# A change to a kernel

A Trainium2 kernel in raw Bass. Each change is traced through the code before it is run; then its result is given, and at the end why.

## The inputs

From the reference program:

~~~python
D_MODEL = 2048
BATCH = 1
SEQ = 256
DEPTH = 1
CHUNK = 64
MEM_LEN = 256
MIX = D_MODEL
EPS = 1e-6
NEG = -1e30
MLA_HEADS = 6
MLA_NOPE = 128
MLA_ROPE = 64
MLA_V = 128
MLA_Q_RANK = 512
MLA_KV_RANK = 256
ROPE_THETA = 10000.0
Q_BLOCK = 128
SSM_INNER = 768
SSM_HEAD_DIM = 64
SSM_HEADS = SSM_INNER // SSM_HEAD_DIM
SSM_GROUPS = 2
SSM_STATE = 128
SSM_CONV = 4
SSM_CONV_DIM = SSM_INNER + 2 * SSM_GROUPS * SSM_STATE
SWA_HEADS = 8
SWA_KV_HEADS = 2
SWA_HEAD_DIM = 64
SWA_WINDOW = 128
SWA_WINDOW_CHUNKS = SWA_WINDOW // CHUNK
X_HEADS = 4
X_HEAD_DIM = 128
D_FF = 5632
FFN_CONV = 3
MLA_COLS = MLA_Q_RANK + MLA_KV_RANK + MLA_ROPE
SSM_COLS = SSM_INNER + SSM_CONV_DIM + SSM_HEADS
SWA_COLS = (SWA_HEADS + 2 * SWA_KV_HEADS) * SWA_HEAD_DIM
IN_COLS = MLA_COLS + SSM_COLS + SWA_COLS
OUT_COLS = MLA_HEADS * MLA_V + SSM_INNER + SWA_HEADS * SWA_HEAD_DIM
kernel_name = "hybrid_mla_ssd_swa_stream_encoder"
~~~

The reference program's inputs, by name, type and shape:

~~~text
x: float32 [1, 256, 2048]
mem: float32 [1, 256, 2048]
positions: int32 [1, 256]
norm_mix: float32 [1, 2048]
w_in: float32 [1, 2048, 3660]
mla_q_norm: float32 [1, 512]
mla_w_uq: float32 [1, 512, 1152]
mla_kv_norm: float32 [1, 256]
mla_w_ukv: float32 [1, 256, 1536]
mla_out_norm: float32 [1, 768]
ssm_conv_w: float32 [1, 4, 1280]
ssm_conv_b: float32 [1, 1280]
ssm_dt_bias: float32 [1, 12]
ssm_a_log: float32 [1, 12]
ssm_d: float32 [1, 12]
ssm_norm: float32 [1, 768]
swa_sinks: float32 [1, 8]
swa_out_norm: float32 [1, 512]
w_out: float32 [1, 2048, 2048]
norm_cross: float32 [1, 2048]
norm_mem: float32 [1, 2048]
cross_wq: float32 [1, 2048, 512]
cross_wkv: float32 [1, 2048, 1024]
cross_wo: float32 [1, 512, 2048]
norm_ffn: float32 [1, 2048]
ffn_w_up: float32 [1, 2048, 11264]
ffn_conv_w: float32 [1, 3, 11264]
ffn_conv_b: float32 [1, 11264]
ffn_w_down: float32 [1, 5632, 2048]
norm_final: float32 [2048]
~~~

## The kernel

This version passes the check below. Parts that the changes do not touch are left out, as marked.

~~~python
from contextlib import ExitStack
import numpy as np
import concourse.bass as bass
from concourse import mybir
F32, F32R, I32 = mybir.dt.float32, mybir.dt.float32r, mybir.dt.int32
ALU, ACT, AX = mybir.AluOpType, mybir.ActivationFunctionType, mybir.AxisListType
P = 128
T = 256
TT = T // P
D = 2048
KD = D // P
M = 256
EPS = 1e-6
NEG = -1e30
FF = 5632
FT = FF // P
# ... lines 17 to 23 left out
N_XK, N_XV, N_CQ, N_KRDT, N_XBC, N_QKV, N_ZA, N_U, N_ZB, N_OUT, N_WQ, N_WO, N_FFN = 0, 4, 8, 14, 15, 25, 31, 34, 38, 41, 57, 61, 65
GROUP = 12
GROUPS = FT // 4
# ... lines 27 to 31 left out
V_FB = V_FW + 3 * 2 * FT
V_MEM = V_FB + 2 * FT
V_ALL = V_MEM + 16
C_ID, C_ONE, C_MLA, C_SWA, C_CAUSAL, C_INV, C_SGN = 0, 128, 256, 640, 1024, 1408, 1409
C_ALL = 1410
A_SWA, A_MLA, A_X = 0, SWA_H, SWA_H + MLA_H
def constant_table():
# ... lines 39 to 51 left out
    c[:, C_SGN] = np.where(q % 64 < 32, -1.0, 1.0)
# ... lines 53 to 62 left out
        self.sem, self.n = sem, 0
# ... lines 64 to 66 left out
    def mark(self, ins, signal):
        ins.then_inc(signal.sem, 1)
        signal.n = signal.n + 1
        self.last = signal
    def settle(self):
        self.eng.wait_ge(self.last.sem, self.last.n)
def encoder(nc, x, mem, positions, norm_mix, w_in, mla_q_norm, mla_w_uq, mla_kv_norm, mla_w_ukv, mla_out_norm,
            ssm_conv_w, ssm_conv_b, ssm_dt_bias, ssm_a_log, ssm_d, ssm_norm, swa_sinks, swa_out_norm, w_out,
            norm_cross, norm_mem, cross_wq, cross_wkv, cross_wo, norm_ffn, ffn_w_up, ffn_conv_w, ffn_conv_b,
            ffn_w_down, norm_final, table, out):
    ctx = ExitStack()
    with ctx:
# ... lines 79 to 81 left out
        def S(name):
            if name not in signals:
                signals[name] = Signal(ctx.enter_context(nc.semaphore(name)))
            return signals[name]
# ... lines 86 to 92 left out
        tab = sb("tab", [P, C_ALL])
# ... lines 94 to 96 left out
        bank = [ctx.enter_context(nc.psum_tensor(f"bank{i}", [P, 512], F32)) for i in range(8)]
        ident, ones = tab[:, C_ID:C_ID + P], tab[:, C_ONE:C_ONE + P]
# ... lines 99 to 108 left out
        cosT, sinT = at(2048, T), at(2304, T)
# ... lines 110 to 135 left out
        mems, xs, junk = at(2560, TT, D), at(6656, TT, D), at(10752, D)
        vrows = at(12800, 6, P)
        posi = at(13568, T)
        ang, kk, kl, tmp4 = at(13824, T), at(14080, T), at(14336, T), at(14592, T)
        mem_rows = at(14848, P)
        junk_v = at(15104, D)
        mem_diag, x_diag = at(17152, TT, P), at(17408, TT, P)
        mem_scale = at(17664, T)
        hres = at(2048 + 14000, TT, D)
        hwork = at(6144, TT, D)
        hjunk = at(2048, 4, 512)
        q_x = at(4096, X_H, T)
        craw, cacc = at(10240, 4, T), at(11264, 4, T)
        sil, prod = at(12288, T), at(12544, T)
        gfin = at(13568, D)
        s_ss, s_var, s_std, s_r, s_t = 0, 2, 4, 6, 8
        s_dcol, s_sink, s_nsink = 10, 16, 24
        s_cols = 32
        s_dall = 96
        stat = sb("stat", [P, 2, 8])
        mem_r = sb("mem_r", [P, TT])
        parts = sb("parts", [P, TT, 4])
        row12 = sb("row12", [SSM_H, 4])
        assert arena.shape[1] >= 18176 + 768 + 256
        block = ctx.enter_context(nc.Block())
        def tail(t):
            return {0: (0, P), 1: (P, T)}[t]
        @block.sync
        def _(sp):
            def raw_free(n):
                sp.wait_ge(S("lo_ready").sem, n - RING + 1)
            def load(n, src, shape, slot=None, off=0):
                slot = n % RING if slot is None else slot
                size = int(np.prod(shape))
                dst = raw[:, slot, off:off + size]
                if len(shape) == 2:
                    dst = dst.rearrange("p (a b) -> p a b", b=shape[1])
                    sp.dma_start(dst, src).then_inc(S(f"raw_landed{slot}").sem, 16)
                else:
                    dst = dst.rearrange("p (a b c) -> p a b c", b=shape[1], c=shape[2])
                    sp.dma_start(dst, src).then_inc(S(f"raw_landed{slot}").sem, 16)
            def rows(w):
                return w[0].rearrange("(k p) c -> p k c", p=P)
            for q in range(4):
                sp.dma_start(mems[:, :, q * 512:(q + 1) * 512],
                             mem[0].rearrange("(t p) d -> p t d", p=P)[:, :, q * 512:(q + 1) * 512]).then_inc(S(f"mem_landed{q}").sem, 16)
            load(0, rows(cross_wkv)[:, :, 0:P], (KD, P))
# ... lines 183 to 188 stand in the diff
            sp.dma_start(posi.bitcast(I32), positions[0].partition_broadcast(P)).then_inc(S("pos_landed").sem, 16)
            sp.dma_start(small[:, s_dall:s_dall + SSM_H], ssm_d[0].partition_broadcast(P)).then_inc(S("params_landed").sem, 16)
            sp.dma_start(small[:, s_sink:s_sink + SWA_H], swa_sinks[0].partition_broadcast(P)).then_inc(S("params_landed").sem, 16)
            sp.dma_start(row12[:, 0:1], ssm_dt_bias.rearrange("l h -> h l")).then_inc(S("params_landed").sem, 16)
            sp.dma_start(row12[:, 1:2], ssm_a_log.rearrange("l h -> h l")).then_inc(S("params_landed").sem, 16)
            raw_free(3)
            load(3, rows(cross_wkv)[:, :, 3 * P:4 * P], (KD, P))
            for g in range(4):
                raw_free(N_XV + g)
                load(N_XV + g, rows(cross_wkv)[:, 4 * g:4 * g + 4, 512:1024], (4, 512))
            def load_columns(first, count, w, col):
                v = rows(w)
                with sp.Fori(0, count // RING) as i:
                    for s in range(RING):
                        n = first + s
                        sp.wait_ge(S("lo_ready").sem, i * RING + (n - RING + 1))
                        load(n, v[:, :, bass.ds(i * (RING * P) + (col + s * P), P)], (KD, P))
                for s in range(count // RING * RING, count):
                    raw_free(first + s)
                    load(first + s, v[:, :, col + s * P:col + (s + 1) * P], (KD, P))
            load_columns(N_CQ, 6, w_in, 0)
            raw_free(N_KRDT)
            slot = raw[:, N_KRDT % RING, :].rearrange("p (k c) -> p k c", c=P)
            for lo_, hi_, col in ((0, ROPE, COL_KR), (ROPE, ROPE + SSM_H, COL_DT)):
                sp.dma_start(slot[:, :, lo_:hi_], rows(w_in)[:, :, col:col + hi_ - lo_]).then_inc(
                    S(f"raw_landed{N_KRDT % RING}").sem, 16)
            load_columns(N_XBC, 10, w_in, COL_XBC)
            load_columns(N_QKV, 6, w_in, COL_Q)
            load_columns(N_ZA, 3, w_in, COL_Z)
            uq = mla_w_uq[0].rearrange("(k p) (h e) -> p k h e", p=P, e=NOPE + ROPE)
            ukv = mla_w_ukv[0].rearrange("(k p) (h e) -> p k h e", p=P, e=NOPE + VD)
            def load4(n, parts):
                raw_free(n)
                off = 0
                for src, k, h, e in parts:
                    dst = raw[:, n % RING, off:off + k * h * e].rearrange("p (k h e) -> p k h e", h=h, e=e)
                    for kt in range(k):
                        sp.dma_start(dst[:, kt], src[:, kt]).then_inc(S(f"raw_landed{n % RING}").sem, 16)
                    off += k * h * e
            load4(N_U, [(uq[:, :, 0:4, 0:NOPE], 4, 4, NOPE)])
            load4(N_U + 1, [(uq[:, :, 4:6, 0:NOPE], 4, 2, NOPE), (uq[:, :, 0:4, NOPE:], 4, 4, ROPE)])
            load4(N_U + 2, [(uq[:, :, 4:6, NOPE:], 4, 2, ROPE), (ukv[:, :, :, 0:NOPE], 2, 6, NOPE)])
            load4(N_U + 3, [(ukv[:, :, :, NOPE:], 2, 6, VD)])
            load_columns(N_ZB, 3, w_in, COL_Z + 3 * P)
            n = N_OUT
# ... lines 234 to 238 left out
            sp.wait_ge(S("out_done").sem, A_X)
            for t in range(TT):
                sp.dma_start(hres[:, t, :], x[0, t * P:(t + 1) * P, :]).then_inc(S("residual_landed").sem, 16)
# ... lines 242 to 247 left out
            sp.wait_ge(S("mix_added").sem, 8)
            sp.dma_start(gfin[:, :], norm_final.partition_broadcast(P)).then_inc(S("gfin_landed").sem, 16)
            with sp.Fori(0, GROUPS) as i:
                for c in range(GROUP):
                    n = N_FFN + c
                    sp.wait_ge(S("lo_ready").sem, i * GROUP + (n - RING + 1))
# ... lines 254 to 259 left out
            for cb in range(4):
                for t in range(TT):
                    sp.wait_ge(S(f"out_ready{t}").sem, cb + 1)
                    sp.dma_start(out[0, t * P:(t + 1) * P, cb * 512:(cb + 1) * 512],
                                 hwork[:, t, cb * 512:(cb + 1) * 512]).then_inc(S("out_stored").sem, 16)
            sp.wait_ge(S("out_stored").sem, 16 * TT * 4)
# ... lines 266 to 268 left out
        def _(act):
            a = Engine(act)
            def split(n, i=None, per=GROUP):
                act.wait_ge(S(f"raw_landed{n % RING}").sem, landed_at(n, i, per))
                if i is not None or n >= RING:
                    before = products(n - RING)
                    act.wait_ge(S("products_done").sem, before if i is None else i * per + before)
                a.mark(act.copy(hi[:, n % RING, :], raw[:, n % RING, :]), S("hi_ready"))
            def token_root(name):
                act.wait_ge(S(f"{name}_var").sem, 1)
                a.mark(act.activation(small[:, s_std:s_std + 2], small[:, s_var:s_var + 2], ACT.Sqrt), S(f"{name}_std"))
            def block_squares(name, added, base):
# ... lines 281 to 287 left out
                token_root(name)
# ... lines 289 to 299 left out
            def feature_hi(name, src, n, dst_h, g_col):
                act.wait_ge(S(f"{name}_scaled").sem, 1)
                for k in range(n):
                    a.mark(act.activation(dst_h[:, k, :], src[:, k, :], ACT.Copy,
                                          scale=vecs[:, g_col + k:g_col + k + 1]), S(f"{name}_hi"))
            def attend_exp(j):
                act.wait_ge(S("negmax_ready").sem, j + 1)
                st = stat[:, j % 2, :]
                if j < A_MLA:
                    for t in range(TT):
                        act.activation(st[:, 4 + t:5 + t], small[:, s_sink + j:s_sink + j + 1], ACT.Exp, bias=st[:, t:t + 1])
                for t in range(TT):
                    c0, c1 = span(j, t)
                    ins = act.activation(ssb[:, j % 2, c0:c1], ssb[:, j % 2, c0:c1], ACT.Exp,
                                         bias=st[:, t:t + 1], accum_out=st[:, 2 + t:3 + t])
                a.mark(ins, S("exp_done"))
            def attend_turned(j):
                act.wait_ge(S("probsT_done").sem, j + 1)
                if j >= 2:
                    act.wait_ge(S("out_done").sem, j - 1)
                w = 512 if j >= A_X else 384
                a.mark(act.copy(pts[:, j % 2, 0:w], bank[5 + j % 2][:, 0:w]), S("probsT_copied"))
            def attend_out(pair):
                act.wait_ge(S("out_done").sem, 2 * pair + 2)
                if pair < A_MLA // 2:
                    ins = act.copy(o_swa[:, pair, :], bank[7][:, 0:T])
                elif pair < A_X // 2:
                    k = 2 * pair - A_MLA
                    ins = act.copy(o_mla[:, k:k + 2, :], bank[7][:, :].rearrange("p (a b) -> p a b", b=T))
                else:
                    k = 2 * pair - A_X
                    ins = act.copy(ch[:, k:k + 2, :], bank[7][:, :].rearrange("p (a b) -> p a b", b=T))
                a.mark(ins, S("out_copied"))
            def wait_product(n):
                act.wait_ge(S("products_done").sem, products(n))
            def take(n, b, dst):
                wait_product(n)
                a.mark(act.copy(dst, bank[b][:, 0:T]), S("tile_taken"))
            act.dma_start(tab[:, 0:2 * P], table[:, 0:2 * P]).then_inc(S("consts_landed").sem, 16)
            act.dma_start(mem_rows[0:16, :], norm_mem.rearrange("l (r c) -> (l r) c", c=P)).then_inc(S("consts_landed").sem, 16)
            act.wait_ge(S("vecs_turned").sem, 1)
            a.mark(act.copy(vecs[:, V_MEM:V_ALL], bank[7][:, V_MEM:V_ALL]), S("vecs_ready"))
            a.settle()
            for g in range(4):
                token_hi("mem", g, V_MEM, g)
# ... lines 345 to 376 stand in the diff
                    for g in (2 * (n - N_XV) - 2, 2 * (n - N_XV) - 1):
# ... lines 378 to 383 stand in the diff
            for n in range(N_CQ, N_CQ + 6):
                split(n + 2)
                take(n, n % 3, cq_raw[:, n - N_CQ, :])
            split(N_KRDT + 2)
            wait_product(N_KRDT)
            b = bank[N_KRDT % 3]
            a.mark(act.copy(krT[0:64, :], b[0:64, 0:T]), S("kr_parts"))
            a.mark(act.copy(krT[64:128, :], b[0:64, 0:T]), S("kr_parts"))
            a.mark(act.copy(dt_rows[0:SSM_H, 0, :], b[64:64 + SSM_H, 0:T]), S("tile_taken"))
            squares("cq", cq_raw[:, 0:4, :], sq_cq, 4)
            squares("ckv", cq_raw[:, 4:6, :], sq_ckv, 2)
            def conv_first(n):
                c = n - N_XBC
                wait_product(n)
                if c >= RING:
                    act.wait_ge(S("xbc_ready").sem, c - RING + 1)
                a.mark(act.activation(convacc[:, n % RING, :], bank[n % 3][:, 0:T], ACT.Identity,
                                      scale=vecs[:, V_CW + 30 + c:V_CW + 31 + c], bias=vecs[:, V_CB + c:V_CB + c + 1]), S("conv_first"))
                a.mark(act.copy(convraw[:, n % RING, :], bank[n % 3][:, 0:T]), S("tile_taken"))
            def conv_silu(n):
                c = n - N_XBC
                act.wait_ge(S("conv_done").sem, c + 1)
                a.mark(act.activation(xbcT[:, c, :], convacc[:, n % RING, :], ACT.Silu), S("xbc_ready"))
            def take_x_tok(b):
                act.wait_ge(S("xbc_turned").sem, b + 1)
                for k in range(2):
                    a.mark(act.copy(x_tok[:, :, (2 * b + k) * P:(2 * b + k + 1) * P],
                                    bank[3 + b][:, k * T:(k + 1) * T].rearrange("p (t c) -> p t c", c=P)), S("x_tok_ready"))
            for n in range(N_XBC, N_XBC + 10):
                split(n + 2)
                if n == 16:
                    act.wait_ge(S("dt_abs").sem, 1)
                    a.mark(act.activation(dt_rows[0:SSM_H, 2, :], dt_rows[0:SSM_H, 2, :], ACT.Exp), S("dt_exp"))
                    a.mark(act.activation(row12[:, 2:3], row12[:, 1:2], ACT.Exp), S("a_exp"))
                if n == 18:
                    act.wait_ge(S("dt_w").sem, 1)
                    a.mark(act.activation(dt_rows[0:SSM_H, 3, :], dt_rows[0:SSM_H, 3, :], ACT.Ln), S("dt_ln"))
                if n == 22:
                    root("cq", rtmp_a)
                    root("ckv", rtmp_b)
                if n == 24:
                    feature_hi("cq", cq_raw, 4, ch, V_CQ)
                if n in (22, 23, 24):
                    take_x_tok(n - 22)
                conv_first(n)
                if n > N_XBC:
                    conv_silu(n - 1)
            for n in range(N_QKV, N_QKV + 6):
                split(n + 2)
# ... lines 433 to 444 left out
            def pair_step(n):
# ... lines 446 to 449 left out
                split(n + 2)
# ... lines 451 to 463 left out
            for n in range(N_ZA, N_OUT + 1):
                if n >= N_PAIR:
                    pair_step(n)
                else:
                    split(n + 2)
# ... lines 469 to 489 left out
            split(44)
# ... lines 491 to 493 left out
            split(45)
            feature_hi("ssm", yT, 6, uh[:, 6:12, :], V_SSM)
            for n in range(44, N_OUT + 16):
                split(n + 2)
# ... lines 498 to 500 left out
            for n in range(N_WQ, N_WQ + 4):
                split(n + 2)
# ... lines 503 to 515 left out
            for n in range(N_WO, N_WO + 4):
                split(n + 2)
# ... lines 518 to 520 left out
            def ffn_group(i, last=False):
# ... lines 522 to 526 left out
                for c in range(GROUP):
# ... lines 528 to 530 left out
                    if not (last and c >= GROUP - 2):
                        split(n + 2, i, GROUP)
                    if c < 8:
# ... lines 534 to 536 left out
                        tile = at_turn(v * FT + k, 4)
                        a.mark(act.activation(cacc[:, s, :], bank[c % 2][:, 0:T], ACT.Identity,
                                              scale=vecs[:, bass.ds(tile + (V_FW + 2 * 2 * FT), 1)],
# ... lines 540 to 556 left out
        def _(dve):
            d = Engine(dve)
            step = S("vector_step")
            def go(ins, signal=None):
                d.mark(ins, signal or step)
                d.settle()
            def split(n, i=None, per=GROUP):
                v = n + 1
                dve.wait_ge(S("hi_ready").sem, v if i is None else i * per + v)
                if i is not None or n >= RING:
                    before = products(n - RING)
                    dve.wait_ge(S("products_done").sem, before if i is None else i * per + before)
                d.mark(dve.tensor_tensor(lo[:, n % RING, :], raw[:, n % RING, :], hi[:, n % RING, :].bitcast(F32), ALU.subtract),
                       S("lo_ready"))
# ... lines 571 to 588 left out
            def tile_squares(name, src):
                go(dve.tensor_tensor_reduce(junk_v, src[:, 1, :], src[:, 1, :], 1.0, 0.0, ALU.mult, ALU.add,
                                            small[:, s_ss + 1:s_ss + 2]))
                dve.wait_ge(S(f"{name}_ss").sem, 1)
# ... lines 593 to 604 left out
            def feature_var(name, b, tmp, dim):
                dve.wait_ge(S(f"{name}_ss").sem, 1)
                go(dve.tensor_scalar(tmp[:, 0, :], bank[b][:, 0:T], 1.0 / dim, EPS, ALU.mult, ALU.add), S(f"{name}_var"))
            def feature_scale(name, src, n, tmp):
                dve.wait_ge(S(f"{name}_std").sem, 1)
                go(dve.reciprocal(tmp[:, 1, :], tmp[:, 1, :]))
                newton(tmp[:, 1, :], tmp[:, 0, :], tmp[:, 2, :])
                go(dve.tensor_tensor(src, src, tmp[:, 1, :].unsqueeze(1).to_broadcast([P, n, T]), ALU.mult), S(f"{name}_scaled"))
            def feature_lo(name, src, n, dst_h, dst_l, g_col):
                dve.wait_ge(S(f"{name}_hi").sem, n)
                for k in range(n):
                    d.mark(dve.scalar_tensor_tensor(out=dst_l[:, k, :], in0=src[:, k, :], scalar=vecs[:, g_col + k:g_col + k + 1],
                                                    in1=dst_h[:, k, :].bitcast(F32), op0=ALU.mult, op1=ALU.subtract), S(f"{name}_lo"))
            def attend_mask(j):
                b, s, st = bank[3 + j % 2], ssb[:, j % 2, :], stat[:, j % 2, :]
                w = 512 if j >= A_X else 384
                dve.wait_ge(S("scores_done").sem, j + 1)
                if j >= 2:
                    dve.wait_ge(S("probsT_done").sem, j - 1)
                if j < A_X:
                    col, scale = (C_SWA, SWA_D ** -0.5) if j < A_MLA else (C_MLA, (NOPE + ROPE) ** -0.5)
                    go(dve.scalar_tensor_tensor(out=s[:, 0:w], in0=b[:, 0:w], scalar=scale, in1=tab[:, col:col + w],
                                                op0=ALU.mult, op1=ALU.add), S("scores_taken"))
                else:
                    go(dve.tensor_scalar(s[:, 0:w], b[:, 0:w], X_D ** -0.5, None, ALU.mult), S("scores_taken"))
                for t in range(TT):
                    c0, c1 = span(j, t)
                    ins = dve.tensor_reduce(st[:, t:t + 1], s[:, c0:c1], AX.X, ALU.max, negate=True)
                    d.mark(ins, S("negmax_ready") if j >= A_MLA and t == 1 else step)
                if j < A_MLA:
                    d.settle()
                    d.mark(dve.tensor_scalar(st[:, 0:2], st[:, 0:2], small[:, s_nsink + j:s_nsink + j + 1], None, ALU.min), S("negmax_ready"))
            def attend_norm(j):
                s, st = ssb[:, j % 2, :], stat[:, j % 2, :]
                dve.wait_ge(S("exp_done").sem, j + 1)
                if j < A_MLA:
                    go(dve.tensor_tensor(st[:, 2:4], st[:, 2:4], st[:, 4:6], ALU.add))
                go(dve.reciprocal(st[:, 6:8], st[:, 2:4]))
                for t in range(TT):
                    c0, c1 = span(j, t)
                    ins = dve.tensor_scalar(s[:, c0:c1], s[:, c0:c1], st[:, 6 + t:7 + t], None, ALU.mult)
                    d.mark(ins, S("probs_ready") if t == 1 else step)
            dve.wait_ge(S("vecs_ready").sem, 1)
            for g in range(4):
                token_lo("mem", g, V_MEM, g)
# ... lines 650 to 660 stand in the diff
            go(dve.tensor_copy(mem_scale, bank[4][:, 0:T]))
            def take_key(n):
# ... lines 663 to 675 stand in the diff
            go(dve.tensor_scalar(ang, ang, tab[:, C_INV:C_INV + 1], None, ALU.mult))
            magic = 1.5 * 2.0 ** 23
            go(dve.tensor_scalar(kk, ang, float(1 / (2 * np.pi)), magic, ALU.mult, ALU.add))
            go(dve.tensor_scalar(kk, kk, -magic, None, ALU.add))
            go(dve.tensor_scalar(kl, kk, magic * 2.0 ** 12, None, ALU.add))
            go(dve.tensor_scalar(kl, kl, -magic * 2.0 ** 12, None, ALU.add))
            go(dve.tensor_tensor(kk, kk, kl, ALU.subtract))
            rest = 2 * np.pi
            for _ in range(4):
                e = 2.0 ** (np.floor(np.log2(rest)) - 10)
                part = float(np.floor(rest / e) * e)
                rest -= part
                go(dve.scalar_tensor_tensor(out=ang, in0=kl, scalar=-part, in1=ang, op0=ALU.mult, op1=ALU.add))
                go(dve.scalar_tensor_tensor(out=ang, in0=kk, scalar=-part, in1=ang, op0=ALU.mult, op1=ALU.add))
            lim = 3.1415925
            go(dve.tensor_scalar(kk, ang, lim, -lim, ALU.min, ALU.max), S("angles_ready"))
# ... lines 692 to 708 stand in the diff
            for t in range(TT):
                d.mark(dve.tensor_scalar(vx[:, t, :], bank[4 + t][:, :], mem_r[:, t:t + 1], None, ALU.mult), S("vx_ready"))
            dve.wait_ge(S("params_landed").sem, 16 * 4)
            for half in range(2):
                rows_ = slice(64 * half, 64 * half + 64)
                go(dve.tensor_copy(small[rows_, s_dcol:s_dcol + 6],
                                   small[rows_, s_dall:s_dall + SSM_H].rearrange("p (t s) -> p t s", s=2)[:, :, half]))
            go(dve.tensor_scalar(small[:, s_nsink:s_nsink + SWA_H], small[:, s_sink:s_sink + SWA_H], -1.0, None, ALU.mult))
            for n in range(N_CQ, N_CQ + 6):
                split(n + 2)
            split(N_KRDT + 2)
            def conv_rest(n):
                c = n - N_XBC
                dve.wait_ge(S("tile_taken").sem, TAKEN_XBC + c + 1)
                s = n % RING
                for k in (1, 2, 3):
                    col = V_CW + 10 * (3 - k) + c
                    go(dve.scalar_tensor_tensor(out=convacc[:, s, k:T], in0=convraw[:, s, 0:T - k], scalar=vecs[:, col:col + 1],
                                                in1=convacc[:, s, k:T], op0=ALU.mult, op1=ALU.add),
                       S("conv_done") if k == 3 else None)
            H = slice(0, SSM_H)
            r0, r1, r2, r3 = (dt_rows[H, k, :] for k in range(4))
            for n in range(N_XBC, N_XBC + 10):
                split(n + 2)
                if n == 15:
                    dve.wait_ge(S("tile_taken").sem, TAKEN_XBC)
                    go(dve.tensor_scalar(r0, r0, row12[:, 0:1], None, ALU.add))
                    go(dve.tensor_scalar(r2, r0, -1.0, None, ALU.mult))
                    go(dve.tensor_tensor(r2, r2, r0, ALU.min), S("dt_abs"))
                    go(dve.tensor_scalar(r0, r0, 0.0, None, ALU.max))
                if n == 17:
                    dve.wait_ge(S("dt_exp").sem, 1)
                    go(dve.tensor_scalar(r3, r2, 1.0, None, ALU.add))
                    go(dve.tensor_scalar(r1, r3, -1.0, None, ALU.add), S("dt_w"))
                    go(dve.tensor_scalar(acum[H, :], r1, 0.0, None, ALU.is_equal))
                    go(dve.tensor_tensor(r1, r1, acum[H, :], ALU.add))
                    go(dve.reciprocal(r1, r1))
                if n == 19:
                    dve.wait_ge(S("dt_ln").sem, 1)
                    go(dve.tensor_tensor(r3, r3, acum[H, :], ALU.add))
                    go(dve.tensor_tensor(r3, r3, r1, ALU.mult))
                    go(dve.tensor_tensor(r3, r3, r2, ALU.mult))
                    go(dve.tensor_tensor(r0, r0, r3, ALU.add))
                if n == 20:
                    dve.wait_ge(S("a_exp").sem, 1)
                    go(dve.tensor_scalar(r1, r0, row12[:, 2:3], -1.0, ALU.mult, ALU.mult))
                    for t in range(TT):
                        go(dve.tensor_tensor_scan(acum[H, t * P:(t + 1) * P], tab[H, C_ONE:C_ONE + P], r1[:, t * P:(t + 1) * P], 0.0,
# ... lines 757 to 770 left out
            split(N_QKV + 2)
            feature_lo("cq", cq_raw, 4, ch, cl, V_CQ)
            split(N_QKV + 3)
            for g in range(2):
                dve.wait_ge(S("cb_done").sem, g + 1)
                go(dve.tensor_tensor(cbm[:, g, :], bank[3 + g][:, 0:384], tab[:, C_CAUSAL:C_CAUSAL + 384], ALU.mult), S("cb_masked"))
# ... lines 777 to 798 left out
            def rotate(tile):
# ... lines 800 to 802 left out
                go(dve.tensor_tensor(rot, rot, sinT, ALU.mult))
                go(dve.tensor_tensor(tile, tile, cosT, ALU.mult))
# ... lines 805 to 809 left out
            for n in range(N_SSD, N_OUT + 1):
# ... lines 811 to 831 left out
                split(n + 2)
# ... lines 833 to 849 left out
            split(44)
# ... lines 851 to 853 left out
            split(45)
            feature_scale("ssm", yT, 6, rtmp_a)
            feature_lo("ssm", yT, 6, uh[:, 6:12, :], ul[:, 6:12, :], V_SSM)
            for n in range(44, N_OUT + 16):
                split(n + 2)
# ... lines 859 to 872 left out
            for n in range(N_WQ, N_WQ + 4):
                split(n + 2)
# ... lines 875 to 889 left out
            for n in range(N_WO, N_WO + 4):
                split(n + 2)
# ... lines 892 to 901 left out
            def ffn_group(i, last=False):
                def at_turn(v, per):
                    return i * per + v
                for c in range(GROUP):
# ... lines 906 to 908 left out
                    if not (last and c >= GROUP - 2):
                        split(n + 2, i, GROUP)
                    if c < 8:
                        s, v, k = c % 4, c % 2, c // 2
                        dve.wait_ge(S("fconv_raw").sem, at_turn(c + 3, 8))
                        for tap in (1, 2):
                            col = at_turn(v * FT + k + (V_FW + (2 - tap) * 2 * FT), 4)
# ... lines 916 to 953 left out
        def _(pe):
# ... lines 955 to 1025 left out
                    pairs = [(q_x[:, h, :], kxT[:, h, :])]
                for t in range(TT):
                    c0, c1 = span(j, t)
                    for m, (q, k) in enumerate(pairs):
                        last = pe.matmul(b[:, c0:c1], q[:, t * P:(t + 1) * P], k[:, 0:c1 - c0], start=(m == 0), stop=(m == len(pairs) - 1))
                last.then_inc(S("scores_done").sem, 1)
            def turn_probs(j):
                pe.wait_ge(S("probs_ready").sem, j + 1)
                if j >= 2:
                    pe.wait_ge(S("probsT_copied").sem, j - 1)
                blocks = [(0, 0), (P, P), (2 * P, 2 * P)] if j < A_X else [(0, 0), (T, P), (P, T), (T + P, T + P)]
                for src, dst in blocks:
                    last = pe.transpose(bank[5 + j % 2][:, dst:dst + P], ssb[:, j % 2, src:src + P], ident)
                last.then_inc(S("probsT_done").sem, 1)
            def head_out(j):
                pe.wait_ge(S("probsT_copied").sem, j + 1)
                if j >= 2 and j % 2 == 0:
                    pe.wait_ge(S("out_copied").sem, j // 2)
                if j == A_X + 2:
                    pe.wait_ge(S("cross_lo").sem, 1)
                if j < A_X:
                    parts_ = [(0, 0, P, 0, True, True), (0, P, T, P, True, False), (1, P, T, 2 * P, False, True)]
                else:
                    parts_ = [(0, 0, T, 0, True, False), (1, 0, T, T, False, True)]
                for kt, q0, q1, c, start, stop in parts_:
                    if j < A_MLA:
                        r, g = 64 * (j % 2), j // 4
                        v, o = v_tok[:, kt, 64 * g:64 * g + 64], bank[7][r:r + 64, q0:q1]
                    else:
                        h = j - A_MLA if j < A_X else j - A_X
                        v, o = (vm if j < A_X else vx)[:, kt, h * P:(h + 1) * P], bank[7][:, T * (j % 2) + q0:T * (j % 2) + q1]
                    last = pe.matmul(o, v, pts[:, j % 2, c:c + q1 - q0], start=start, stop=stop)
                last.then_inc(S("out_done").sem, 1)
            def both(f, pair):
                f(2 * pair)
                f(2 * pair + 1)
            pe.wait_ge(S("consts_landed").sem, 32)
            pe.transpose(bank[7][:, V_MEM:V_ALL], mem_rows[0:16, :], tab[0:16, C_ID:C_ID + 16]).then_inc(S("vecs_turned").sem, 1)
            for g in range(8):
                pe.wait_ge(S(f"mem_landed{g // 2}").sem, 16)
                if g == 7:
                    pe.wait_ge(S("vecs_ready").sem, 1)
                turn_group("mem", mems, g, g)
            for n in range(N_XK, N_XK + 4):
                ready(n)
# ... lines 1071 to 1077 stand in the diff
                    last.then_inc(S("vecs_turned").sem, 1)
                if n == 1:
                    spread_scale("mem", mem_diag, 4)
            for n in range(N_XV, N_XV + 4):
                ready(n)
# ... lines 1083 to 1092 stand in the diff
            for n in range(N_CQ, N_CQ + 6):
                ready(n)
                if n >= N_CQ + 3:
                    pe.wait_ge(S("tile_taken").sem, n - N_CQ - 2)
                tile_product(n, n % 3, lo_signal=with_lo)
                with_lo = None
            ready(N_KRDT)
            pe.wait_ge(S("tile_taken").sem, 4)
            tile_product(N_KRDT, N_KRDT % 3, ROPE + SSM_H)
            def w_in_tile(n, mid=None):
                ready(n)
                pe.wait_ge(S("tile_taken").sem, TAKEN_XBC + n - N_XBC - 2)
                tile_product(n, n % 3, mid=mid)
            def turn_x(b):
                pe.wait_ge(S("xbc_ready").sem, 2 * b + 2)
                for k in (2 * b, 2 * b + 1):
                    for t in range(TT):
                        o = (k % 2) * T + t * P
                        last = pe.transpose(bank[3 + b][:, o:o + P], xbcT[:, k, t * P:(t + 1) * P], ident)
                last.then_inc(S("xbc_turned").sem, 1)
            for n in range(N_XBC, N_QKV + 2):
                if n == 21:
                    square_sum("cq", sq_cq, 4, 7)
                    square_sum("ckv", sq_ckv, 2, 6)
                if n == 22:
                    pe.wait_ge(S("dt_rows_ready").sem, 1)
                    pe.wait_ge(S("ckv_var").sem, 1)
                    for k, (row, t) in enumerate(((0, 0), (0, 1), (2, 0), (2, 1), (3, 0))):
                        last = pe.transpose(bank[6][:, 12 * k:12 * k + 12], dt_rows[0:SSM_H, row, t * P:(t + 1) * P],
                                            tab[0:SSM_H, C_ID:C_ID + SSM_H])
                    last.then_inc(S("dt_turned").sem, 1)
                if n in (22, 23, 24):
                    pe.wait_ge(S("vx_ready").sem, 2)
                    turn_x(n - 22)
                if n == 26:
                    pe.wait_ge(S("x_tok_ready").sem, 6)
                    pe.wait_ge(S("xbc_ready").sem, 10)
                    for g in range(2):
                        b = bank[3 + g]
                        pe.matmul(b[:, 0:T], xbcT[:, 6 + g, 0:P], xbcT[:, 8 + g, :], start=True, stop=True)
                        pe.matmul(b[:, T:T + P], xbcT[:, 6 + g, P:T], xbcT[:, 8 + g, P:T], start=True, stop=True).then_inc(S("cb_done").sem, 1)
                w_in_tile(n)
            def spread(h):
                if h < 2:
                    pe.wait_ge(S("cb_masked").sem, h + 1)
                else:
                    pe.wait_ge(S("seg_ready").sem, h - 1)
                pe.matmul(bank[3 + h % 2][:, 0:T], tab[0:SSM_H, C_ID + h:C_ID + h + 1].to_broadcast([SSM_H, P]), acum[0:SSM_H, :],
# ... lines 1141 to 1260 left out
                ready(n)
                if n == N_WQ:
                    pe.wait_ge(S("hx_lo").sem, 16)
                if n == N_WQ + 3:
                    pe.wait_ge(S("tile_taken").sem, TAKEN_U + 19)
                    both(turn_probs, A_X // 2)
                def mid():
                    if n == N_WQ + 2:
                        pe.wait_ge(S("tile_taken").sem, TAKEN_U + 20)
                        both(scores, A_X // 2)
                    if n == N_WQ + 3:
                        both(head_out, A_X // 2)
                tile_product(n, n % 3, mid=mid)
            pe.wait_ge(S("tile_taken").sem, TAKEN_U + 22)
            both(scores, A_X // 2 + 1)
            pe.wait_ge(S("cross_lo").sem, 1)
            ready(N_WO)
            row_product(N_WO, ch, cl, 0, 0, True, False, signal=False, ks=range(2))
            both(turn_probs, A_X // 2 + 1)
            ready(N_WO + 1)
            row_product(N_WO + 1, ch, cl, 0, 2, True, False, signal=False, ks=range(2))
            both(head_out, A_X // 2 + 1)
            pe.wait_ge(S("cross_lo").sem, 2)
            for cb in (0, 1):
                row_product(N_WO + cb, ch, cl, 0, 2 * cb, False, True, ks=range(2, 4))
            for cb in (2, 3):
                ready(N_WO + cb)
                row_product(N_WO + cb, ch, cl, 0, 2 * cb, True, True)
            for g in range(8):
                turn_group("hf", hwork, g, g)
            pe.wait_ge(S("hf_lo").sem, 16)
            with pe.Fori(0, GROUPS) as i:
                for c in range(8):
                    n = N_FFN + c
                    ready(n, i, GROUP)
                    pe.wait_ge(S("fconv_raw").sem, i * 8 + (c + 1))
                    tile_product(n, c % 2)
                for c in (8, 9):
                    pe.wait_ge(S("gated_lo").sem, i * 4 + 3)
                    ready(N_FFN + c, i, GROUP)
                    row_product(N_FFN + c, ch, cl, 0, FFN_BANKS[c - 8], True, False, signal=False, ks=range(3))
                pe.wait_ge(S("gated_lo").sem, i * 4 + 4)
                for c in (8, 9):
                    row_product(N_FFN + c, ch, cl, 0, FFN_BANKS[c - 8], False, True, ks=range(3, 4))
                for c in (10, 11):
                    ready(N_FFN + c, i, GROUP)
# ... lines 1307 to 1313 stand in the diff
TAKEN_XBC = 7
TAKEN_U = TAKEN_XBC + 16 + 3
N_SSD = 27
N_PAIR = 33
def z_bank(n):
    return n % 3 if n < N_U else (n - N_ZB + 1) % 3
def pair_of(n):
    if N_PAIR <= n < N_PAIR + A_MLA // 2:
        return n - N_PAIR
    if N_ZB <= n < N_OUT:
        return n - N_ZB + A_MLA // 2
    return None
def span(j, t):
    if j >= A_X:
        return t * 256, (t + 1) * 256
    return (0, 128) if t == 0 else (128, 384)
def ssd_exp(h, act, a, S, dec):
    act.wait_ge(S("seg_ready").sem, h + 1)
    a.mark(act.activation(dec[:, h % 4, :], dec[:, h % 4, :], ACT.Exp), S("decay_ready"))
_INS = ['x', 'mem', 'positions', 'norm_mix', 'w_in', 'mla_q_norm', 'mla_w_uq', 'mla_kv_norm', 'mla_w_ukv',
        'mla_out_norm', 'ssm_conv_w', 'ssm_conv_b', 'ssm_dt_bias', 'ssm_a_log', 'ssm_d', 'ssm_norm', 'swa_sinks',
        'swa_out_norm', 'w_out', 'norm_cross', 'norm_mem', 'cross_wq', 'cross_wkv', 'cross_wo', 'norm_ffn',
        'ffn_w_up', 'ffn_conv_w', 'ffn_conv_b', 'ffn_w_down', 'norm_final']
def kernel(**inputs):
    import numpy as _np
    import concourse.bacc as _bacc
    from concourse import mybir as _mybir
    from concourse.bass_utils import run_bass_kernel_spmd as _run
    nc = _bacc.Bacc("TRN2", target_bir_lowering=False, num_devices=1)
    arrays, args = {}, []
    for name in _INS:
        arr = _np.ascontiguousarray(inputs[name])
        arrays[f"in_{name}_dram"] = arr
        args.append(nc.dram_tensor(f"in_{name}_dram", arr.shape, _mybir.dt.from_np(arr.dtype), kind="ExternalInput").ap())
    arrays["table_dram"] = constant_table()
    args.append(nc.dram_tensor("table_dram", (P, C_ALL), F32, kind="ExternalInput").ap())
    args.append(nc.dram_tensor("out_0_dram", (1, T, D), F32, kind="ExternalOutput").ap())
    encoder(nc, *args)
    r = _run(nc, [arrays], core_ids=[0])
    return r.results[0]["out_0_dram"]
~~~

## The check

Each version is built for the chip and then run in the instruction-level simulator with its race detector on. The run must end, and the outputs must be finite and agree with the reference within bounds. A version can fail by a data race, a semaphore race, a deadlock, NaN or inf, wrong values, a read of memory that it has not written, or a refusal by the build. The simulator fills memory that was never written with NaN and refuses most reads of bytes that still belong to an earlier tile. The race detector takes semaphore waits and drains, with what follows from them, as order. Queue order serves between TensorE's matmuls and transposes, except in the row-tile case below; on another engine it does not order a compute instruction's write after an earlier compute instruction's read, whatever the distance. It also counts as data races, when nothing orders them, two engines on one PSUM bank and 32-partition quadrant, reads included; two matmuls from different row tiles of one tiling mode into one bank and quadrant; and two Pool instructions in which different Q7 cores both read or both write the same 16 partitions, the cores being counted from each operand's start partition. A wait on an engine's compute instruction covers its earlier compute instructions. Most reads of SBUF or PSUM bytes last written under another tensor's name are refused, padding included.

## Change 1, to the kernel above

~~~diff
--- before.py
+++ after.py
@@ -183,6 +183,17 @@
             for q in range(4):
                 sp.wait_ge(S(f"mem_landed{q}").sem, 16)
             load(1, rows(cross_wkv)[:, :, P:2 * P], (KD, P))
+            vectors = S("vectors_landed").sem
+            sp.dma_start(tab[:, 2 * P:], table[:, 2 * P:]).then_inc(vectors, 16)
+            at_row = 0
+            for v, n in ((norm_mix, 16), (norm_cross, 16), (norm_ffn, 16), (mla_q_norm, 4),
+                         (mla_kv_norm, 2), (mla_out_norm, 6), (ssm_norm, 6), (swa_out_norm, 4), (ssm_conv_b, 10)):
+                sp.dma_start(vrows[at_row:at_row + n, 0, :], v.rearrange("l (r c) -> (l r) c", c=P)).then_inc(vectors, 16)
+                at_row += n
+            sp.dma_start(vrows[0:40, 1, :], ssm_conv_w[0].rearrange("k (r c) -> (k r) c", c=P)).then_inc(vectors, 16)
+            for k in range(3):
+                sp.dma_start(vrows[0:2 * FT, 2 + k, :], ffn_conv_w[0, k].rearrange("(r c) -> r c", c=P)).then_inc(vectors, 16)
+            sp.dma_start(vrows[0:2 * FT, 5, :], ffn_conv_b[0].rearrange("(r c) -> r c", c=P)).then_inc(vectors, 16)
             load(2, rows(cross_wkv)[:, :, 2 * P:3 * P], (KD, P))
             for t in range(TT):
                 sp.dma_start(xs[:, t, :], x[0, t * P:(t + 1) * P, :]).then_inc(S("x_landed").sem, 16)
@@ -345,32 +356,18 @@
             split(0)
             for g in range(4, 8):
                 token_hi("mem", g, V_MEM, g)
-            consts = S("vectors_landed").sem
-            act.dma_start(tab[:, 2 * P:], table[:, 2 * P:]).then_inc(consts, 16)
-            at_row = 0
-            for v, n in ((norm_mix, 16), (norm_cross, 16), (norm_ffn, 16), (mla_q_norm, 4),
-                         (mla_kv_norm, 2), (mla_out_norm, 6), (ssm_norm, 6), (swa_out_norm, 4), (ssm_conv_b, 10)):
-                act.dma_start(vrows[at_row:at_row + n, 0, :], v.rearrange("l (r c) -> (l r) c", c=P)).then_inc(consts, 16)
-                at_row += n
-            act.dma_start(vrows[0:40, 1, :], ssm_conv_w[0].rearrange("k (r c) -> (k r) c", c=P)).then_inc(consts, 16)
-            for k in range(3):
-                act.dma_start(vrows[0:2 * FT, 2 + k, :], ffn_conv_w[0, k].rearrange("(r c) -> r c", c=P)).then_inc(consts, 16)
-            act.dma_start(vrows[0:2 * FT, 5, :], ffn_conv_b[0].rearrange("(r c) -> r c", c=P)).then_inc(consts, 16)
+            split(1)
             a.mark(act.activation(junk, mems[:, 0, :], ACT.Square, accum_out=small[:, s_ss:s_ss + 1]), S("mem_ss"))
-            split(1)
+            split(2)
             token_root("mem")
-            split(2)
             act.wait_ge(S("vecs_turned").sem, 2)
             a.mark(act.copy(vecs[:, 0:V_MEM], bank[3][:, 0:V_MEM]), S("vecs_ready"))
             a.settle()
             split(3)
             act.wait_ge(S("x_landed").sem, 32)
             a.mark(act.activation(junk, xs[:, 0, :], ACT.Square, accum_out=small[:, s_ss:s_ss + 1]), S("x_ss"))
+            token_root("x")
             split(4)
-            token_root("x")
-            for f in range(2):
-                act.wait_ge(S("angles_ready").sem, f + 1)
-                a.mark(act.activation((sinT, cosT)[f], (kk, kl)[f], ACT.Sin), S("sincos"))
             split(5)
             for n in range(N_XV, N_XV + 4):
                 if n > N_XV:
@@ -378,6 +375,10 @@
                         act.wait_ge(S("products_done").sem, products(n - 1))
                         token_hi("x", g, V_MIX, X_BANKS[g])
                 split(n + 2)
+                if n == N_XV + 1:
+                    for f in range(2):
+                        act.wait_ge(S("angles_ready").sem, f + 1)
+                        a.mark(act.activation((sinT, cosT)[f], (kk, kl)[f], ACT.Sin), S("sincos"))
             wait_product(N_XV + 3)
             for g in (6, 7):
                 token_hi("x", g, V_MIX, X_BANKS[g])
@@ -650,11 +651,11 @@
             split(0)
             for g in range(4, 8):
                 token_lo("mem", g, V_MEM, g)
+            split(1)
             tile_squares("mem", mems)
-            split(1)
+            split(2)
             token_rsqrt("mem")
             diagonal("mem", mem_diag)
-            split(2)
             for t in range(TT):
                 go(dve.tensor_copy(mem_r[:, t:t + 1], small[:, s_r + t:s_r + t + 1]))
             dve.wait_ge(S("mem_spread").sem, 1)
@@ -663,13 +664,16 @@
                 dve.wait_ge(S("products_done").sem, products(n))
                 d.mark(dve.tensor_tensor(kxT[:, n, :], bank[n % 3][:, 0:T], mem_scale, ALU.mult), S("key_taken"))
             dve.wait_ge(S("x_landed").sem, 32)
-            tile_squares("x", xs)
             take_key(0)
             split(3)
+            tile_squares("x", xs)
             token_rsqrt("x")
             diagonal("x", x_diag)
             take_key(1)
             split(4)
+            take_key(2)
+            split(5)
+            take_key(3)
             dve.wait_ge(S("pos_landed").sem, 16)
             dve.wait_ge(S("vectors_landed").sem, N_VECTORS)
             go(dve.tensor_copy(ang, posi.bitcast(I32)))
@@ -692,17 +696,15 @@
             go(dve.tensor_scalar(tmp4, ang, float(np.pi / 2), float(-2 * np.pi), ALU.is_gt, ALU.mult))
             go(dve.scalar_tensor_tensor(out=kl, in0=ang, scalar=float(np.pi / 2), in1=tmp4, op0=ALU.add, op1=ALU.add))
             go(dve.tensor_scalar(kl, kl, lim, -lim, ALU.min, ALU.max), S("angles_ready"))
-            split(5)
-            take_key(2)
-            take_key(3)
-            dve.wait_ge(S("sincos").sem, 1)
-            go(dve.tensor_scalar(sinT, sinT, tab[:, C_SGN:C_SGN + 1], None, ALU.mult))
             for n in range(N_XV, N_XV + 4):
                 if n > N_XV:
                     for g in (2 * (n - N_XV) - 2, 2 * (n - N_XV) - 1):
                         dve.wait_ge(S("products_done").sem, products(n - 1))
                         token_lo("x", g, V_MIX, X_BANKS[g])
                 split(n + 2)
+                if n == N_XV + 2:
+                    dve.wait_ge(S("sincos").sem, 1)
+                    go(dve.tensor_scalar(sinT, sinT, tab[:, C_SGN:C_SGN + 1], None, ALU.mult))
             dve.wait_ge(S("products_done").sem, products(N_XV + 3))
             for g in (6, 7):
                 token_lo("x", g, V_MIX, X_BANKS[g])
@@ -1071,7 +1073,7 @@
                 if n == 3:
                     pe.wait_ge(S("key_taken").sem, 1)
                 tile_product(n, n % 3, lo_signal="mem_lo" if n == 0 else None)
-                if n == 0:
+                if n == 1:
                     pe.wait_ge(S("vectors_landed").sem, N_VECTORS)
                     for k, (r, col) in enumerate(((V_ROWS_A, 0), (40, V_CW), (88, V_FW), (88, V_FW + 88), (88, V_FW + 176), (88, V_FB))):
                         last = pe.transpose(bank[3][:, col:col + r], vrows[0:r, k, :], tab[0:r, C_ID:C_ID + r])
@@ -1083,10 +1085,13 @@
                 g = n - N_XV
                 row_product(n, uh, ul, 4 * g, 4, g == 0, g == 3)
                 if g == 0:
+                    pe.wait_ge(S("key_taken").sem, 2)
+                    pe.wait_ge(S("vecs_ready").sem, 2)
+                if g == 2:
                     pe.wait_ge(S("key_taken").sem, 4)
-                    pe.wait_ge(S("vecs_ready").sem, 2)
+                    pe.wait_ge(S("x_lo").sem, 2)
                 if g == 3:
-                    pe.wait_ge(S("x_lo").sem, 4)
+                    pe.wait_ge(S("x_lo").sem, 6)
                 for gg in (2 * g, 2 * g + 1):
                     turn_scaled("x", xs, x_diag, gg, X_BANKS[gg])
             with_lo = "x_lo"
@@ -1307,7 +1312,7 @@
                     if c == 11:
                         pe.wait_ge(S("ffn_added").sem, i * 8 + 2)
                     row_product(N_FFN + c, ch, cl, 0, FFN_BANKS[c - 8], True, True)
-X_BANKS = (0, 1, 2, 3, 6, 7, 0, 1)
+X_BANKS = (1, 3, 6, 7, 0, 1, 3, 6)
 FFN_BANKS = (2, 4, 6, 2)
 OUT_ORDER = (3, 0, 1, 2)
 N_VECTORS = 16 * (1 + 9 + 1 + 3 + 1)
~~~

### Trace

1. The hunks, in order.
- SP: 15 DMAs (`tab[:, 2 * P:]`, `vrows`) on `vectors_landed`, between `load(1)` and `load(2)`.
- ACT: those DMAs leave; `split(1)` and `split(2)` move ahead of `mem_ss` and `token_root("mem")`; `token_root("x")` precedes `split(4)`; `sincos` leaves this place.
- ACT loop: `sincos` after `split(N_XV + 3)`, that is at n = 5 after `split(7)`.
- DVE: `split(1)`, `split(2)` earlier; `tile_squares("x")` after `split(3)`; `take_key(2)`, `split(5)`, `take_key(3)` ahead of the angles.
- DVE loop: the `sinT` sign multiply at n = 6 after `split(8)`.
- PE: the vector transposes into bank 3 after tile 1 instead of tile 0; waits at g = 0, 2, 3 change.
- `X_BANKS` becomes `(1, 3, 6, 7, 0, 1, 3, 6)`.

2. SP's DMAs. The row counts are 16+16+16+4+2+6+6+4+10 = 80 rows in `vrows[:, 0]`, 40 in index 1, 88 in indices 2 to 5. `vrows` at 12800 has 768 columns and ends at 13568, where `posi` starts; `junk` ends at 12800. The columns of `tab` written here start at 2P, and ACT's own DMA writes 0 to 2P: disjoint. Nothing printed uses these bytes earlier. The total is 15 × 16 = 240 = `N_VECTORS`. Can a partial count satisfy a wait? Both waits, PE's and DVE's, ask for the full 240, so the Trainium skill's rule that only the full increment means landed is kept. The loop variables `v, n` in the SP body shadow nothing that is read later: `load` and `raw_free` take `n` as an argument, and `n = N_OUT` is assigned before the left-out use. SP waits for nothing but `mem_landed` before them. Closed.

3. First phase for deadlock; with loads 0 to 2 free and `raw_free(3)` the first wait, RING is 3.
ACT: split(0), token_hi 4..7, split(1), `mem_ss`, split(2), `token_root("mem")` waiting for `mem_var`, then `vecs_turned` ≥ 2.
DVE: split(0), token_lo 4..7, split(1) (`hi_ready` ≥ 2), `tile_squares("mem")` (waits `mem_ss`), split(2) (`hi_ready` ≥ 3), `token_rsqrt`, `diagonal`.
ACT's split(2) does not depend on DVE's variance, and ACT issues it before it waits for `mem_var`, which DVE raises in `token_rsqrt`, after its own split(2). No cycle.
PE: tile 0, then `ready(1)`, tile 1, `vectors_landed`, transposes with `vecs_turned`, then `spread_scale("mem", mem_diag, 4)`. The diagonal needs `mem_std`, which ACT gives before its `vecs_turned` wait. DVE then gets `mem_spread`. No cycle.

4. Second phase. DVE: `take_key(0)` (products(0)), split(3) needs ACT's split(3), which follows `vecs_turned` 2 from PE at n = 1. DVE `tile_squares("x")` needs `x_ss`, issued by ACT after split(3) and `x_landed`. ACT `token_root("x")` needs `x_var` from DVE's `token_rsqrt("x")`, which follows it. DVE `token_rsqrt("x")`, `take_key(1)`, split(4) needing ACT's split(4) after products(1). `take_key(2)` needs products(2); split(5) likewise; `take_key(3)` needs products(3). PE tile 3 needs `lo_ready` 4 and `key_taken` 1, both before. Closed.

5. Shared columns `s_ss`, `s_var`, `s_std` between mem and x. ACT's x Square writes `s_ss` and `junk`: is the DVE read of the mem sum over? ACT has passed `mem_var` in `token_root("mem")`, which DVE raises after reading `s_ss` and which itself follows `mem_ss`; this also orders the two `junk` writes. DVE's new write of `s_ss + 1` follows its own settled work. Its write of `s_var` for x follows `mem_std`, which ACT's read of `s_var` raised. ACT's write of `s_std` for x waits `x_var`, after the mem Newton steps. `mem_r` is copied from `s_r` before x overwrites it. Closed.

6. Bank 3 for the vector transposes. Its last readers are token_hi and token_lo of mem group 3. Tile 1's `ready(1)` wants `lo_ready` 2, and DVE's split(1) follows token_lo 0..7 and itself waits `hi_ready` 2, after every token_hi. So all eight banks' mem reads precede the transposes. Bank 4 for `spread_scale` closes by the same wait. DVE's copy of bank 4 into `mem_scale` precedes split(3), so `row_product` at n = 4 (`lo_ready` 5) cannot overtake it.

7. X banks, g by g.
g = 0: groups 0, 1 to banks 1 and 3. Bank 1 held key 1: `key_taken` ≥ 2. Bank 3 held the vectors: `vecs_ready` ≥ 2. `take_key(2)` and `take_key(3)` may still read banks 2 and 0, which PE leaves alone here. The rows accumulate in banks 4 and 5, as the `vx` reads of `bank[4 + t]` show.
g = 1: groups 2, 3 to banks 6 and 7. Last used by mem groups 6, 7; covered by `lo_ready` 2. Bank 7's `V_MEM:V_ALL` part was read before `vecs_ready` 1, awaited at g = 7 of the mem turns.
g = 2: groups 4, 5 to banks 0 and 1. Bank 0 held key 3: `key_taken` ≥ 4. Bank 1 held group 0: `x_lo` ≥ 2. Is it two increments per group? token_lo is left out, but `hx_lo` ≥ 16 and `hf_lo` ≥ 16 stand for 8 groups of such names, giving two each.
g = 3: groups 6, 7 to banks 3 and 6, held by groups 1 and 2: `x_lo` ≥ 6 covers groups 0 to 2. Exactly enough.

8. Do these waits deadlock? Group 0 is taken by DVE at n = 5 after products(4), before split(7). PE at g = 2 needs only `lo_ready` 7 (split(6), n = 4) before it. At g = 3, `ready(7)` needs split(7) at n = 5; `x_lo` ≥ 6 needs group 2 at n = 6, which needs products(5) and the turns of g = 1. Both precede. At n = 7 DVE takes groups 4, 5 after g = 2. The last two follow products(7) and the g = 3 turns. Closed.

9. After the loop, tile 8 writes bank 2, last read by `take_key(2)`, covered by `key_taken` 4. Tile 9 writes bank 0 (group 4) and tile 10 bank 1 (group 5): is a read still open? `ready(9)` wants `lo_ready` 10, DVE's split(9), which follows token_lo 4, 5 at n = 7. Closed without the left-out `x_lo` waits inside `tile_product`. Banks 3, 6, 7 are next written at n = 21 and later, far behind the same engine's later `lo_ready` signals.

10. Sine and cosine. ACT at n = 5 waits `angles_ready` 1 and 2, which DVE raises before its XV loop; DVE then needs split(6), already issued by ACT at n = 4. DVE at n = 6 waits `sincos` ≥ 1, raised by f = 0, the `sinT` write, so the in-place multiply reads finished data. `cosT` is covered for later rotations by later `hi_ready` waits, since a wait on an ACT compute instruction covers its earlier compute instructions. `kk` and `kl` are not rewritten by printed code between the angles and that read. Later reuse of the area by ACT would be ordered through hi, lo and product signals. Are the angle inputs there? DVE still waits `pos_landed` and `vectors_landed`. Lines 110 to 135, which place other views of the arena, are left out; nothing printed shows an overlap with 2048 to 2560 in this window.

11. Vectors in use: ACT settles `vecs_ready` before its x token_hi; DVE's token_lo presumably waits for the `x_hi` that follows, and split(3) is behind it anyway through `hi_ready` 4. Closed.

12. No fault was found. The riskiest access is PE's turn of groups 6 and 7 into banks 3 and 6 at g = 3, closed by `pe.wait_ge(S("x_lo").sem, 6)`; next is group 5 into bank 1, closed by `x_lo` ≥ 2. What remains is the left-out helpers. The forecast is that the version passes.

Verdict before the run: it passes the check (chance of passing: 90 in 100).

### Result

The version passed the check.

## Why change 1 passed

A near version failed with a data race:

~~~text
PsumBankConflict: PSUM bank conflict (core 0): PE WRITE(bank2) and the earlier Activation READ(bank2) both use PSUM bank 2, partitions 0-31, and nothing orders them: the earlier instruction is Activation instruction #47 and engine PE is only synchronized with Activation instructions through #43.
Prior Instruction I-522 : ACT Activation out=[dt.float32r@uh_set+2816:[[4096, 128], [1, 256]]] in=[dt.float32@bank2_set+256:[[512, 128], [1, 256]], 0, dt.float32@vecs_set+11:[[488, 128], [1, 1]], 0] func=ActivationFunctionType.Copy  update:S[x_hi]++1
[cut]
~~~

From that version to this one:

~~~diff
--- before.py
+++ after.py
@@ -1090,6 +1090,7 @@
                 if g == 2:
                     pe.wait_ge(S("key_taken").sem, 4)
+                    pe.wait_ge(S("x_lo").sem, 2)
                 if g == 3:
-                    pe.wait_ge(S("x_lo").sem, 4)
+                    pe.wait_ge(S("x_lo").sem, 6)
                 for gg in (2 * g, 2 * g + 1):
                     turn_scaled("x", xs, x_diag, gg, X_BANKS[gg])
@@ -1312,5 +1313,5 @@
                         pe.wait_ge(S("ffn_added").sem, i * 8 + 2)
                     row_product(N_FFN + c, ch, cl, 0, FFN_BANKS[c - 8], True, True)
-X_BANKS = (1, 3, 6, 7, 0, 2, 1, 3)
+X_BANKS = (1, 3, 6, 7, 0, 1, 3, 6)
 FFN_BANKS = (2, 4, 6, 2)
 OUT_ORDER = (3, 0, 1, 2)
~~~

The tightest place is the hand-over of x group banks to the input tiles that follow. At n = 7 both ACT and DVE still read groups 4 and 5, and PE goes from the last `turn_scaled` to `tile_product(n, n % 3, ...)`. Tile 8 goes to bank 2, tile 9 to bank 0, tile 10 to bank 1.

`X_BANKS = (1, 3, 6, 7, 0, 1, 3, 6)` leaves bank 2 to `take_key(2)`, and `key_taken` 4 at g = 2 covers that read. Groups 4 and 5 sit in banks 0 and 1. Tile 9 needs split(9), which DVE issues after their token_lo; tile 10 comes later still.

The near version put group 5 in bank 2. Its message shows ACT reading `bank2_set+256` with scale `vecs_set+11`, the second half of group 5, with PE ordered only through Activation #43, not #47. The writer is likely tile 8: split(8) stands at n = 6, before that read.

Moving group 5 to bank 1 needs `x_lo` 2, and groups 6 and 7 in banks 3 and 6 need `x_lo` 6; the first wait was added at g = 2, and the one at g = 3 was raised from 4 to 6. The rule, from the PSUM page and the message, is that two engines on one bank and quadrant need an order, reads included.

On a chip. No chip run of this version is shown, and a pass in the simulator leaves that open.

The trace in hindsight. Step 9 decided it: tile 8 takes bank 2, whose last reader is `take_key(2)`, while tiles 9 and 10 reach the banks of groups 4 and 5 only after split(9). Step 7 recounted the re-use inside the groups: `x_lo` 2 for bank 1, 6 for banks 3 and 6. Step 7's two increments per group was inferred from `hx_lo` and `hf_lo`, step 11 said "presumably", step 10 left the arena's other views open, and the meaning of `ready` and RING = 3 rest on left-out lines. The passing run settles these doubts for the simulator.

To carry over. When a table of PSUM banks is permuted, check each bank's last reader against the next writer after the loop as well as inside it, and see whether the semaphore count that writer waits for was raised before or after that read.
